# A change to a kernel

A Trainium2 kernel in Tile. Each change is traced through the code before it is run; then its result is given, and at the end why.

## The inputs

From the reference program:

~~~python
D_MODEL = 1024
BATCH = 1
SEQ = 1024
DEPTH = 1
DEC_BATCH = 8
DEC_SEQ = 1
PAST_LEN = 8192
PAGE_SIZE = 128
D_MIX = D_MODEL
D_GDN = D_MIX // 2
D_SGU = D_MIX - D_GDN
GDN_HEADS = 4
GDN_DK = D_GDN // GDN_HEADS
GDN_DV = D_GDN // GDN_HEADS
GDN_CHUNK = 64
CONV_W = 4
D_QKV = 3 * D_GDN
SGU_HEADS = 4
SGU_DH = D_SGU // SGU_HEADS
SGU_CHUNK = 128
D_FF = 4 * D_MODEL
D_PLE = 256
D_IN = D_QKV + D_GDN + 2 * GDN_HEADS + 2 * D_SGU
EPS = 1e-6
kernel_name = 'hybrid_gdn_chunkmlp_decode_step'
_first_inputs = setup_inputs
_narrow_inputs = setup_inputs
~~~

The reference program's inputs, by name, type and shape:

~~~text
x_prompt: float32 [1, 1024, 1024]
x_sample: float32 [8, 1, 1024]
state_conv: float32 [1, 8, 3, 1536]
state_gdn: float32 [1, 8, 4, 128, 128]
p_prompt: float32 [1, 1, 1024, 256]
p_sample: float32 [1, 8, 1, 256]
g_mix: float32 [1, 1024]
w_in: float32 [1, 1024, 3080]
w_conv: float32 [1, 4, 1536]
a_log: float32 [1, 4]
dt_bias: float32 [1, 4]
gdn_norm: float32 [1, 128]
sgu_ln_g: float32 [1, 512]
sgu_ln_b: float32 [1, 512]
w_s: float32 [1, 4, 128, 128]
b_s: float32 [1, 4, 128]
w_out: float32 [1, 1024, 1024]
g_ff: float32 [1, 1024]
w_up: float32 [1, 1024, 4096]
w_down: float32 [1, 4096, 1024]
g_ple: float32 [1, 1024]
w_ple: float32 [1, 256, 1024]
w_ple_gate: float32 [1, 1024, 1024]
g_final: float32 [1024]
~~~

## The kernel

This version passes the check below. Parts that the changes do not touch are left out, as marked.

~~~python
from contextlib import ExitStack
from itertools import islice
import concourse.bass as bass
import concourse.tile as tile
from concourse import mybir
from concourse._compat import with_exitstack
from concourse.masks import make_identity
F32 = mybir.dt.float32
F32R = mybir.dt.float32r
I32 = mybir.dt.int32
AF = mybir.ActivationFunctionType
ALU = mybir.AluOpType
PSUM = bass.MemoryType.PSUM
DRAM = bass.MemoryType.DRAM
P = 128
T = 1024
TS = 8
NT = T + TS
D = 1024
KD = D // P
NH = 4
NU = T // P
DPLE = 256
EPS = 1e-6
PRI = 1000
# ... lines 26 to 40 stand in the diff
CONV = 10
KK = 15.02
MRG = 2.32
INV = 49.38
RB_W = 10.0
ROW0 = 2.5
ROW = 2.5
FIN0 = 5.0
# ... lines 49 to 51 left out
LATE = 1
# ... lines 53 to 106 left out
):
    nc = tc.nc
    V, S, G, PE, SY = nc.vector, nc.scalar, nc.gpsimd, nc.tensor, nc.sync
    def pool(name, bufs=1, space=None, side=None):
        kw = {} if space is None else {"space": space}
        if side is not None:
            kw["side"] = side
        if space is not DRAM:
            kw["reuse_waits"] = "tile"
        return tc.tile_pool(name=name, bufs=bufs, **kw)
    cst = ctx.enter_context(pool("cst", side="right"))
    wst = ctx.enter_context(pool("wst", 1, side="right"))
    wsp = ctx.enter_context(pool("wsp", RING, side="right"))
    dram = ctx.enter_context(pool("dram", 1, DRAM))
    slx = ctx.enter_context(ExitStack())
# ... lines 122 to 124 left out
    ident = cst.tile([P, P], F32, name="ident")
    make_identity(nc, ident)
    ones = cst.tile([P, P], F32, name="ones")
    G.memset(ones, 1.0)
    def f32(ap):
        return ap.bitcast(F32)
    def split(dst_hi, dst_lo, src, hi_eng, lo_eng):
        if hi_eng is S:
            S.copy(dst_hi, src)
# ... lines 134 to 139 stand in the diff
    def form(src, hi_eng=S, lo_eng=V):
        hi = wsp.tile([P, 512], F32R, tag="whi", name="whi").rearrange("p (a b) -> p a b", a=4)
        lo = wsp.tile([P, 512], F32R, tag="wlo", name="wlo").rearrange("p (a b) -> p a b", a=4)
        if len(src.shape) == 4:
            a = src.shape[1]
            split(hi.rearrange("p (a c) b -> p a c b", a=a), lo.rearrange("p (a c) b -> p a c b", a=a), src, hi_eng, lo_eng)
        else:
            split(hi, lo, src, hi_eng, lo_eng)
        return hi, lo
    def load_w(src, lo_eng=V, prio=PRI, by_m=False):
        st = wst.tile([P, 1024], F32, tag="st", name="st")
        with tc.high_priority(prio):
            if by_m:
# ... lines 153 to 155 left out
                parts = [v[:, :, j, :] for j in range(2)]
            else:
                v = st.rearrange("p (a b) -> p a b", a=8)
                SY.dma_start(v, src)
                parts = [v[:, 4 * j : 4 * j + 4, :] for j in range(2)]
            return [form(x, lo_eng=lo_eng) for x in parts]
    def by_k(w, j):
        return [w[k // 4][j][:, k % 4, :] for k in range(KD)]
    gps = [None]
    def gemm_steps(whi, wlo, xs, evac, blocks=range(NB), sizes=BLK):
        nk = len(whi)
        for n in blocks:
            o, w = sizes[n]
            ps = gps[0].tile([P, BW], F32, tag="g", name="g")
            for k in range(nk):
                xh, xl = xs[k][0][:, o : o + w], xs[k][1][:, o : o + w]
                PE.matmul(ps[:, :w], lhsT=whi[k], rhs=xh, start=(k == 0), stop=False)
                PE.matmul(ps[:, :w], lhsT=wlo[k], rhs=xh, start=False, stop=False)
                PE.matmul(ps[:, :w], lhsT=whi[k], rhs=xl, start=False, stop=(k == nk - 1))
                if k == nk - 1:
                    with tc.high_priority(PRI):
                        evac(ps, n, o, w)
                yield 3 * w * 0.000425
    clock = [0.0]
    tasks = []
    def spawn(gen, delay=0.0):
        tasks.append([clock[0] + delay, gen])
# ... lines 183 to 189 left out
    def weave(main):
        for cost in main:
            clock[0] += cost
            wake()
# ... lines 194 to 208 left out
    def rsqrt_act(pl, out, a, tag):
# ... lines 210 to 214 left out
        V.scalar_tensor_tensor(t, in0=r, scalar=-0.5, in1=a, op0=ALU.mult, op1=ALU.mult)
        V.tensor_mul(t, t, r)
        V.scalar_tensor_tensor(out, in0=t, scalar=1.5, in1=r, op0=ALU.add, op1=ALU.mult)
    xfm_d = dram.tile([KD, P, NT], F32, name="xfm_d")
    row_d = dram.tile([16, 1152], F32, name="row_d")
    gc_d = dram.tile([NH, T], F32, name="gc_d")
    rb_d = dram.tile([NH, T], F32, name="rb_d")
    inv_d = dram.tile([2, NH, 4, NU, 32, 32], F32, name="inv_d")
    ck_d = dram.tile([NH, NU, P, 5, P], F32, name="ck_d")
# ... lines 224 to 230 stand in the diff
        ra1 = mix.enter_context(pool("ra1"))
        sr = mix.enter_context(pool("sr"))
        RA = [(ra1 if i < 8 else ra2).tile([P, NT], F32R, name=f"ra{i}") for i in range(16)]
        mc = mix.enter_context(pool("mc"))
        sm = mix.enter_context(pool("sm", 2))
        def pst(name, shape=(P, 512), tag="pp", bufs=PP):
            return pss.tile(list(shape), F32, tag=tag, bufs=bufs, name=name)
# ... lines 238 to 241 left out
        xt = []
        def load_x(c):
            tg, nb = (("kt", 1), ("vt", 1), ("dt", 1), ("va", 1), ("at", 2), ("at", 2), ("sf", 2), ("sf", 2), ("kp", 1))[c]
            t = sr.tile([P, NT], F32, tag=tg, bufs=nb, name="xt")[:, :D]
# ... lines 246 to 265 left out
        ps = prx.tile([P, 81], F32, tag="rB", bufs=1, name="vT")
        PE.transpose(ps, vrow, ident[:81, :81])
        V.tensor_copy(vec, ps)
        gmix, gff, gple, gfin = (vec[:, 8 * i : 8 * i + 8] for i in range(4))
# ... lines 270 to 272 left out
        G.affine_select(triu, ones, pattern=[[1, P]], compare_op=ALU.is_ge, fill=0.0, base=0, channel_multiplier=-1)
# ... lines 274 to 322 left out
        xs = [(RA[2 * k], RA[2 * k + 1]) for k in range(KD)]
# ... lines 324 to 326 left out
        pss = mix.enter_context(pool("pss", 1, PSUM))
# ... lines 328 to 423 left out
            def evac(ps, n, o, w):
                S.copy(pre[:, 3 + o : 3 + o + w], ps[:, :w])
# ... lines 426 to 446 left out
        gated = []
# ... lines 448 to 457 left out
            ssf = sm.tile([P, 2 * NU], F32, tag="ss", name="ssf")
# ... lines 459 to 490 left out
            at = sr.tile([P, T], F32, tag="at", bufs=2, name="at")
# ... lines 492 to 628 left out
                s2 = tn.tile([P, P], F32, tag="st", bufs=2, name="st")
# ... lines 630 to 647 left out
            f = sm.tile([P, NU], F32, tag="of", bufs=4, name="of")
# ... lines 649 to 654 left out
        def gdn_out(h, z):
# ... lines 656 to 660 left out
            for u0 in (0, 4):
                cs = slice(u0 * P, u0 * P + 512)
                o = tn.tile([P, 512], F32, tag="sq", bufs=2, name="oh")
                SY.dma_start(o, or_d[h, :, cs])
                with tc.high_priority(PRI):
                    V.tensor_mul(v3(o), v3(o), f[:, u0 : u0 + 4, None].to_broadcast([P, 4, P]))
                yield OUTW
                ps = transposes(o, 0, "oT")
                V.scalar_tensor_tensor(z[:, cs], in0=ps, scalar=gdnn, in1=z[:, cs], op0=ALU.mult, op1=ALU.mult)
                yield 1.0
# ... lines 671 to 678 stand in the diff
            at = yield from gdn_gates(h, kq)
            sf = yield from gdn_inverse(h, at)
            while len(scanned) < h or "values" not in gs[h]:
                yield 0.5
            yield from gdn_scan(h, gs[h], sf)
            scanned.append(h)
        def values(h, vf):
# ... lines 686 to 706 left out
            def evac(ps, n, o, w):
                S.activation(t[:, o : o + w], ps[:, :w], func)
# ... lines 709 to 809 left out
                vc = tn.tile([P, NH, P], F32, tag="sq", bufs=2, name="vc")
# ... lines 811 to 839 left out
            wsn = sr.tile([P, NT], F32, tag="at", bufs=2, name="wsn")[:, :512].rearrange("p (h s) -> p h s", h=NH)
# ... lines 841 to 868 left out
        us = []
# ... lines 870 to 889 left out
                    z = sr.tile([P, NT], F32, tag="at", bufs=2, name="z")
                yield from unit_to(z, AF.Silu)
                spawn(gdn_out(h, z), GO)
        with tc.manual_schedule(engines={mybir.EngineType.PE}):
# ... lines 894 to 896 left out
            for r4 in range(0, 32, 8):
                ub = sr.tile([P, 8, P], F32, tag="va", name="ub")
                SY.dma_start(ub, us_d[r4 : r4 + 8, :].partition_broadcast(P))
                sv3 = load_s0(r4 // TS)
                G.tensor_mul(sv3, sv3, egf[:, r4 : r4 + 8, None].to_broadcast([P, 8, P]))
                G.tensor_mul(ub, ub, kq_s[:, r4 : r4 + 8, 0:1].to_broadcast([P, 8, P]))
                G.tensor_add(sv3, sv3, ub)
# ... lines 904 to 917 stand in the diff
            out_plan = [out_src(half, m) for half in range(2) for m in range(4)]
            wq_out = [load_w(out_plan.pop(0), by_m=True)]
            def out_half(half, done):
                xs = [(RA[8 * half + 2 * k], RA[8 * half + 2 * k + 1]) for k in range(4)]
                sizes = QBLK if half else BLK
                for m in range(4):
                    ws = wq_out.pop(0)
# ... lines 925 to 932 left out
                    if half == 0:
                        for j in range(2):
                            yield from steps(j, range(NB))
                    else:
                        for tp in range(2):
                            for j in range(2):
                                yield from steps(j, (2 * tp, 2 * tp + 1))
                            done(m, tp)
# ... lines 941 to 966 stand in the diff
        weaving.__enter__()
# ... lines 968 to 1003 stand in the diff
            with tc.high_priority(PRI):
                ra = wst.tile([P, 2, 4, P], F32, tag="st", name="ra")
                rb = [tp.tile([P, 4, P], F32, tag="rb", bufs=4, name="rb") for _ in range(2)]
                a11, a22, a21, a12 = ra[:, 0], ra[:, 1], *rb
                for a, u, half in ((a11, 0, 0), (a22, 1, 1), (a21, 1, 0), (a12, 0, 1)):
                    SY.dma_start(a, up_quarter(2 * p + u, half))
            yield form(a11)
# ... lines 1011 to 1014 left out
            s2 = tp.tile([P, 4, P], F32, tag="sb", bufs=1, name="s2")
# ... lines 1016 to 1020 left out
            yield form(a12)
            s4 = tp.tile([P, 4, P], F32, tag="sa", bufs=1, name="s4")
            G.tensor_sub(s4, a12, s2)
            yield form(s4)
    def up_stage():
        source = up_forms()
        forms = [next(source) for _ in range(RING)]
        for p in range(16):
# ... lines 1029 to 1101 stand in the diff
    with tc.manual_schedule(engines={mybir.EngineType.PE}):
        spawn(up_rows())
# ... lines 1104 to 1231 stand in the diff
        y = y_prompt[0, c * P : (c + 1) * P, :] if c < NU else y_sample[:, 0, :]
        if a == 0:
            S.activation(yo[:r, 0:512], ps[:r], AF.Copy, scale=tok[:r, c : c + 1])
# ... lines 1235 to 1277 stand in the diff
                y_out(c, a, yt(c, a, pss, "s2"), tok, yo)
                yield YT
    gated = []
# ... lines 1281 to 1300 stand in the diff
                yo = wst.tile([P, D], F32, tag="st", name="yo")
            for a in range(2):
                y_out(c, a, yts[c, a], tok, yo)
_INS = [
    "x_prompt", "x_sample", "state_conv", "state_gdn", "p_prompt", "p_sample", "g_mix", "w_in", "w_conv", "a_log",
    "dt_bias", "gdn_norm", "sgu_ln_g", "sgu_ln_b", "w_s", "b_s", "w_out", "g_ff", "w_up", "w_down", "g_ple", "w_ple",
    "w_ple_gate", "g_final",
# ... lines 1308 to 1311 left out
def kernel(**inputs):
# ... lines 1313 to 1318 left out
    for name in _INS:
        a = _np.ascontiguousarray(inputs[name])
        arrays[f"in_{name}"] = a
        args.append(nc.dram_tensor(f"in_{name}", a.shape, mybir.dt.from_np(a.dtype), kind="ExternalInput").ap())
    for i, shape in enumerate(_OUTS):
        args.append(nc.dram_tensor(f"out_{i}", shape, F32, kind="ExternalOutput").ap())
# ... lines 1325 to 1328 left out
~~~

## The check

Each version is built for the chip and then run in the instruction-level simulator with its race detector on. The run must end, and the outputs must be finite and agree with the reference within bounds. A version can fail by a data race, a semaphore race, a deadlock, NaN or inf, wrong values, a read of memory that it has not written, or a refusal by the build. The simulator fills memory that was never written with NaN and refuses most reads of bytes that still belong to an earlier tile. Tile gives a tile its slot at its first write; tiles of one tag take their slots in the order in which the code first writes them, while other ready work may be reordered; a deadlock over slots is found when the kernel is built.

## Change 1, to the kernel above

~~~diff
--- before.py
+++ after.py
@@ -26,15 +26,15 @@
 BLK = [(0, 384), (384, 384), (768, 264)]
 BW = 384
 NB = len(BLK)
-HB = NT // 4
-QBLK = [(i * HB, HB) for i in range(4)]
-STEPS = (("P1", 0, "A", True), ("P4", 6, "C", True), ("P5", 3, "D", True), ("P6", 5, "A", False),
-         ("P7", 4, "B", True), ("P2", 2, "A", True), ("P3", 1, "D", False))
-FREE = [x[1] for x in STEPS]
+WT = (256, 260)
+QBLK = [(0, 256), (256, 256), (512, 260), (772, 260)]
+TOFF = (0, 256)
+STEPS = (("P1", "A", True), ("P4", "C", True), ("P5", "D", True), ("P6", "A", False),
+         ("P7", "B", True), ("P2", "A", True), ("P3", "D", False))
 TURN0 = [(0, 0), (1, 0), (0, 1), (2, 0), (1, 1), (2, 1)] + [(i, t) for i in range(3, 7) for t in range(2)]
 TURN = [(i, t) for i in range(7) for t in range(2)]
 RING = 4
-DBLK = (2, 2, 4, 4, 4, 4, 4, 4, 4)
+DSTEPS = (("P1", 0), ("P5", 4), ("P6", 5), ("P7", 6), ("P4", 3), ("P2", 1), ("P3", 2))
 PP = 3
 XF = 6
 HOP = 1.34
@@ -134,6 +134,14 @@
         else:
             hi_eng.tensor_copy(dst_hi, src)
         lo_eng.tensor_sub(dst_lo, src, f32(dst_hi))
+    def permuted(dst, src, o, w):
+        c = min(o + w, 768)
+        out = [(dst[:, o:c], src[:, o:c])] if o < c else []
+        if o + w > 768:
+            out.append((dst[:, 772:1028], src[:, 768:1024]))
+            out.append((dst[:, 512:1032].rearrange("p (a b) -> p a b", a=2)[:, :, 256:260],
+                        src[:, T:NT].rearrange("p (a b) -> p a b", a=2)))
+        return out
     def split_gain(dst, src, gain):
         S.activation(dst[0], src, AF.Copy, scale=gain)
         V.scalar_tensor_tensor(dst[1], in0=src, scalar=gain, in1=f32(dst[0]), op0=ALU.mult, op1=ALU.subtract)
@@ -224,7 +232,8 @@
     us_d = dram.tile([32, P], F32, name="us_d")
     or_d = dram.tile([NH, P, T], F32, name="or_d")
     vs_d = dram.tile([NH, P, NT], F32, name="vs_d")
-    h_d = dram.tile([32, P, 2, NT], F32, name="h_d")
+    f_d = dram.tile([4, 7, P, 8 * 258], F32, name="f_d")
+    x1_d = dram.tile([KD, P, NT], F32, name="x1_d")
     psx = ctx.enter_context(ExitStack())
     gps[0] = psx.enter_context(pool("psg", 6 - PP, PSUM))
     with ExitStack() as mix:
@@ -671,8 +680,8 @@
             while not x_used:
                 yield 0.5
             for o, w in BLK:
-                b = slice(o, o + w)
-                split(RA[8 + 2 * h][:, b], RA[9 + 2 * h][:, b], z[:, b], S, V)
+                for (hi, src), (lo, _) in zip(permuted(RA[8 + 2 * h], z, o, w), permuted(RA[9 + 2 * h], z, o, w)):
+                    split(hi, lo, src, S, V)
         def chain(h, kq):
             while not gated:
                 yield 0.5
@@ -904,14 +913,16 @@
                 SY.dma_start(gdn_sample[0, :, r4 // TS].rearrange("t k v -> k t v"), sv3)
             for o, w in BLK:
                 for h in range(NH):
-                    split(RA[2 * h][:, o : o + w], RA[2 * h + 1][:, o : o + w], us[h][:, o : o + w], S, V)
+                    for (hi, src), (lo, _) in zip(permuted(RA[2 * h], us[h], o, w), permuted(RA[2 * h + 1], us[h], o, w)):
+                        split(hi, lo, src, S, V)
             X1 = [sl.tile([P, NT], F32, tag="pre", bufs=2, name="x1") for _ in range(2)]
             for _ in range(2):
                 xk = sl.tile([P, 2, NT], F32, tag="kq", bufs=2, name="x1")
                 X1 += [xk[:, 0, :], xk[:, 1, :]]
             X1 += [sl.tile([P, NT], F32, tag="fo", bufs=2, name="x1") for _ in range(2)]
             for m in range(KD):
-                SY.dma_start(X1[m], xfm_d[m])
+                for dst, src in permuted(X1[m], xfm_d[m], 0, NT):
+                    SY.dma_start(dst, src)
             def out_src(half, m):
                 r0 = 512 * (1 - half)
                 return w_out[0, r0 : r0 + 512, :].rearrange("(k p) (j m c) -> m p k j c", p=P, j=2, c=P)[m]
@@ -941,26 +952,29 @@
             weave(out_half(0, None))
             drain()
         mix.close()
-        fst = ctx.enter_context(pool("fst"))
-        FB = fst.tile([P, 14, 8 * HB], F32R, name="fb")
-        Q = fst.tile([P, 8, HB], F32, name="q8")
+        fx = ExitStack()
+        fst = fx.enter_context(pool("fst"))
+        FB = [(fst.tile([P, 4, 4128], F32R, name="fb"), 3), (fst.tile([P, 3, 4128], F32R, name="fa"), 0)]
+        qst = fx.enter_context(pool("qst"))
+        Q = qst.tile([P, 8 * 260], F32, name="q8")
         def xform(k, tp):
-            H2 = HB // 2
-            cells = FB[:, 7 * tp : 7 * tp + 7, :]
+            w = WT[tp]
+            h2 = w // 2
             for s in range(2):
-                q = Q[:, 4 * s : 4 * s + 4, :].rearrange("p a (b c) -> p (a b) c", b=2)
+                q = Q[:, 1040 * s : 1040 * s + 8 * h2].rearrange("p (a b) -> p a b", a=8)
                 with tc.high_priority(2 * PRI):
-                    for i in range(2):
-                        x = X1[k + 4 * i][:, 2 * HB * tp : 2 * HB * tp + 2 * HB].rearrange("p (a b) -> p a b", a=2)
-                        S.activation(q[:, 2 * i : 2 * i + 2], x[:, :, H2 * s : H2 * s + H2],
-                                     AF.Copy, scale=gff[:, k + 4 * i : k + 4 * i + 1])
-                    G.tensor_sub(q[:, 4:6], q[:, 0:1].to_broadcast([P, 2, H2]), q[:, 1:3])
-                    G.tensor_sub(q[:, 6], q[:, 2], q[:, 4])
-                    G.tensor_sub(q[:, 7], q[:, 3], q[:, 6])
-                    hi = cells[:, :, HB * k + H2 * s : HB * k + H2 * s + H2]
-                    lo = cells[:, :, HB * (k + 4) + H2 * s : HB * (k + 4) + H2 * s + H2]
-                    S.copy(hi, q[:, 1:8])
-                    V.tensor_sub(lo, q[:, 1:8], f32(hi))
+                    for i, slots in ((0, q[:, 0:8:7]), (1, q[:, 5:7])):
+                        x = X1[k + 4 * i][:, 512 * tp : 512 * tp + 2 * w].rearrange("p (a b) -> p a b", a=2)
+                        S.activation(slots, x[:, :, h2 * s : h2 * s + h2], AF.Copy, scale=gff[:, k + 4 * i : k + 4 * i + 1])
+                    G.tensor_sub(q[:, 2:5:2], q[:, 7:8].to_broadcast([P, 2, h2]), q[:, 0:7:6])
+                    G.tensor_sub(q[:, 3], q[:, 6], q[:, 2])
+                    G.tensor_sub(q[:, 1], q[:, 5], q[:, 3])
+                    c0 = 2048 * tp + w * k + h2 * s
+                    for fb, i0 in FB[::-1]:
+                        hi, lo = fb[:, :, c0 : c0 + h2], fb[:, :, c0 + 4 * w : c0 + 4 * w + h2]
+                        qi = q[:, i0 : i0 + fb.shape[1]]
+                        S.copy(hi, qi)
+                        V.tensor_sub(lo, qi, f32(hi))
         def up_quarter(u, half):
             return w_up[0, 512 * half : 512 * half + 512, u * P : u * P + P].rearrange("(k p) m -> p k m", p=P)
         weaving = tc.manual_schedule(engines={mybir.EngineType.PE, mybir.EngineType.Pool})
@@ -968,36 +982,44 @@
         weave(out_half(1, xform))
     ra2x.close()
     psx.close()
-    x1p = ctx.enter_context(pool("x1p", side="right"))
-    rr = x1p.tile([P, NT], F32, name="rr")
-    def tok_stat(ss, power, chunks=range(NU + 1), more=None):
+    def chunk(v, c):
+        return v[:, :, 512:516] if c == NU else v[:, c // 2 % 2, TOFF[c // 4] + c % 2 * P : TOFF[c // 4] + c % 2 * P + P]
+    def tok_sums(ps, ss, chunks, more=None):
+        for c in chunks:
+            r = P if c < NU else TS
+            v = chunk(ss, c)
+            if c == NU:
+                s8 = tp.tile([P, 2, 4], F32, tag="s8", bufs=1, name="s8")
+                V.tensor_copy(s8, v)
+                v = s8.rearrange("p a b -> p (a b)")
+            PE.matmul(ps[:r, c : c + 1], lhsT=v, rhs=ones[:, 0:1], start=True, stop=not more)
+            if more:
+                PE.matmul(ps[:r, c : c + 1], lhsT=more[c], rhs=ones[:, 0:1], start=False, stop=True)
+    def tok_mean(tok, ps, chunks):
+        for c0 in sorted({c // 2 * 2 for c in chunks if c < NU}):
+            V.tensor_scalar(tok[:, c0 : c0 + 2], ps[:, c0 : c0 + 2], 1.0 / D, EPS, op0=ALU.mult, op1=ALU.add)
+        if NU in chunks:
+            V.tensor_scalar(tok[:TS, 8:9], ps[:TS, 8:9], 1.0 / D, EPS, op0=ALU.mult, op1=ALU.add)
+    def tok_stat(ss, chunks=range(NU + 1), more=None):
         ps = pss.tile([P, 16], F32, tag="s2", name="ms")
         tok = tp.tile([P, 9], F32, tag="tok", bufs=2, name="tok")
         V.memset(tok, 1.0)
-        for c in chunks:
-            r = P if c < NU else TS
-            PE.matmul(ps[:r, c : c + 1], lhsT=ss[:, c * P : c * P + r], rhs=ones[:, 0:1], start=True, stop=not more)
-            if more:
-                d = (c - more[1]) * P
-                PE.matmul(ps[:r, c : c + 1], lhsT=more[0][:, d : d + r], rhs=ones[:, 0:1], start=False, stop=True)
-        tok_power(tok, ps, power, chunks, more)
+        tok_sums(ps, ss, chunks, more)
+        tok_mean(tok, ps, chunks)
+        (rsqrt_act if more else rsqrt)(tp, tok[:, :], tok[:, :], "rp")
         return tok
-    def tok_power(tok, ps, power, chunks, fast=None):
-        c0, c1 = chunks[0], min(chunks[-1] + 1, NU)
-        V.tensor_scalar(tok[:, c0:c1], ps[:, c0:c1], 1.0 / D, EPS, op0=ALU.mult, op1=ALU.add)
-        if chunks[-1] == NU:
-            V.tensor_scalar(tok[:TS, 8:9], ps[:TS, 8:9], 1.0 / D, EPS, op0=ALU.mult, op1=ALU.add)
-        if power != 1:
-            (rsqrt_act if fast else rsqrt)(tp, tok[:, :], tok[:, :], "rp")
-    def row_stat(tok, out, i, ps):
+    def row_put(tok, i, ps):
         PE.transpose(ps[:9, :], tok, ident)
         row = tp.tile([9, P], F32, tag="row", bufs=1, name="row")
         V.tensor_copy(row, ps[:9, :])
         SY.dma_start(row_d[i : i + 1, :].rearrange("o (a b) -> (o a) b", a=9), row)
-        SY.dma_start(out, row_d[i, :NT].partition_broadcast(P))
+    def row_get(out, i):
+        for t in range(2):
+            SY.dma_start(out[:, :, TOFF[t] : TOFF[t] + 256],
+                         row_d[i, 512 * t : 512 * t + 512].rearrange("(a b) -> a b", a=2).partition_broadcast(P))
+        SY.dma_start(out[:, :, 512:516], row_d[i, T:NT].rearrange("(a b) -> a b", a=2).partition_broadcast(P))
     ust = ExitStack()
     tp = ust.enter_context(pool("ut", 2, side="right"))
-    th = ust.enter_context(pool("th", 2, side="right"))
     pu = ust.enter_context(pool("pu", 1, PSUM))
     def up_forms():
         for p in range(16):
@@ -1029,73 +1051,86 @@
             bank, u1, u2, u3 = {}, {}, {}, {}
             turn = TURN if p else TURN0
             for n, (i, t) in enumerate(turn):
-                name, f, b, first = STEPS[i]
+                name, b, first = STEPS[i]
                 wh, wl = forms[7 * p + i]
+                w = WT[t]
                 if first:
-                    bank[b, t] = pu.tile([P, 512], F32, tag=f"{b}{t}", name=b)[:, :HB]
+                    bank[b, t] = pu.tile([P, 512], F32, tag=f"{b}{t}", name=b)[:, :w]
                 ps = bank[b, t]
-                x = FB[:, 7 * t + f, :].rearrange("p (j k c) -> p j k c", j=2, c=HB)
+                fb, i0 = FB[i < 3]
+                x = fb[:, i - i0, 2048 * t : 2048 * t + 8 * w].rearrange("p (j k c) -> p j k c", j=2, c=w)
                 for k in range(4):
                     for j, (a, c) in enumerate(((wh, 0), (wl, 0), (wh, 1))):
                         PE.matmul(ps, lhsT=a[:, k, :], rhs=x[:, c, k, :], start=(first and k == 0 and j == 0),
                                   stop=(k == 3 and j == 2), skip_group_check=True)
                     if k < 3:
-                        yield 3 * HB * 0.000455
+                        yield 3 * w * 0.000455
                 if (i, t) not in turn[n + 1 :] and (i, 1 - t) not in turn[n + 1 :]:
-                    forms += [w for w in (next(source, None),) if w]
-                q = Q[:, 4 * t : 4 * t + 4, :]
+                    forms += [f for f in (next(source, None),) if f]
+                q = Q[:, 1024 * t : 1024 * t + 4 * w].rearrange("p (a b) -> p a b", a=4)
                 with tc.high_priority(PRI):
                     if name == "P1":
-                        u1[t] = tp.tile([P, HB], F32, tag="u1", name="u1")
+                        u1[t] = tp.tile([P, 260], F32, tag="u1", name="u1")[:, :w]
                         S.copy(u1[t], ps)
                     elif name == "P6":
-                        u2[t] = tp.tile([P, HB], F32, tag="u2", name="u2")
+                        u2[t] = tp.tile([P, 260], F32, tag="u2", name="u2")[:, :w]
                         S.copy(u2[t], ps)
                     elif name == "P7":
-                        u3[t] = tp.tile([P, HB], F32, tag="u3", name="u3")
+                        u3[t] = tp.tile([P, 260], F32, tag="u3", name="u3")[:, :w]
                         V.tensor_add(u3[t], u2[t], ps)
                         V.tensor_add(q[:, 2], u3[t], bank["D", t])
-                        V.tensor_add(q[:, 3], u3[t], bank["C", t])
+                        V.tensor_add(q[:, 1], u3[t], bank["C", t])
                     elif name == "P2":
-                        V.tensor_add(q[:, 1], u1[t], ps)
+                        V.tensor_add(q[:, 0], u1[t], ps)
                     elif name == "P3":
-                        V.tensor_add(q[:, 0], u2[t], ps)
-                if name == "P7":
-                    hidden(2 * p + 1, t, q[:, 2:4])
-                elif name == "P3":
-                    hidden(2 * p, t, q[:, 0:2])
-                yield 3 * HB * 0.000455
-    def hidden(u, t, q):
-        S.activation(q, q, AF.Relu)
-        hs = th.tile([P, 2, 2 * HB], F32R, tag="hs", name="hs")
-        v = hs.rearrange("p j (a b) -> p j a b", a=2)
-        S.activation(v[:, 0], q, AF.Square)
-        G.tensor_mul(q, q, q)
-        V.tensor_sub(v[:, 1], q, f32(v[:, 0]))
-        SY.dma_start(h_d[u, :, :, 2 * HB * t : 2 * HB * t + 2 * HB], f32(hs))
+                        V.tensor_add(q[:, 3], u2[t], ps)
+                if name in ("P7", "P3"):
+                    for func in (AF.Relu, AF.Square):
+                        v = q[:, 1:3] if name == "P7" else q[:, 0:4:3]
+                        S.activation(v, v, func)
+                if name == "P3":
+                    dforms(p, t, q)
+                yield 3 * w * 0.000455
+    def dforms(p, t, q):
+        w = WT[t]
+        tt = tp.tile([P, 4 * 260], F32, tag="tt", name="tt")[:, : 4 * w].rearrange("p (a b) -> p a b", a=4)
+        G.tensor_sub(tt[:, 1:4:2], q[:, 3:4].to_broadcast([P, 2, w]), q[:, 0:3:2])
+        G.tensor_sub(tt[:, 2], q[:, 2], tt[:, 1])
+        G.tensor_sub(tt[:, 0], q[:, 1], tt[:, 2])
+        c0 = 1024 * t + w * (p % 4)
+        SY.dma_start(f_d[p // 4, 0:3, :, c0 : c0 + w].rearrange("f p c -> p f c"), q[:, 0:3])
+        SY.dma_start(f_d[p // 4, 3:7, :, c0 : c0 + w].rearrange("f p c -> p f c"), tt)
     def up_rows():
         tok = tp.tile([P, 9], F32, tag="tok", bufs=2, name="tok")
         V.memset(tok, 1.0)
-        for o, w in ((0, 256), (256, 256), (512, 256), (768, 264)):
-            ss = tp.tile([P, 264], F32, tag="sq0", bufs=1, name="ssu")
-            S.activation(ss[:, :w], X1[0][:, o : o + w], AF.Square)
+        for m in range(KD):
+            SY.dma_start(x1_d[m], X1[m])
+            yield 3.0
+        for t in range(2):
+            w = 2 * WT[t]
+            b = slice(512 * t, 512 * t + w)
+            ss = tp.tile([P, 520], F32, tag="sq0", bufs=1, name="ssu")
+            S.activation(ss[:, :w], X1[0][:, b], AF.Square)
             for m in range(1, KD):
-                q = tp.tile([P, 264], F32, tag="sq1", bufs=1, name="qu")
-                S.activation(q[:, :w], X1[m][:, o : o + w], AF.Square)
+                q = tp.tile([P, 520], F32, tag="sq1", bufs=1, name="qu")
+                S.activation(q[:, :w], X1[m][:, b], AF.Square)
                 G.tensor_add(ss[:, :w], ss[:, :w], q[:, :w])
                 yield 5.0
             yield 5.0
             ps = pu.tile([P, 512], F32, tag="B0", name="ms")
-            chunks = range(o // P, (o + w + P - 1) // P)
-            for c in chunks:
-                r = P if c < NU else TS
-                PE.matmul(ps[:r, c : c + 1], lhsT=ss[:, c * P - o : c * P - o + r], rhs=ones[:, 0:1], start=True, stop=True)
+            v = ss[:, :w].rearrange("p (a b) -> p a b", a=2)
+            for c in range(4 * t, 4 * t + 4):
+                PE.matmul(ps[:, c : c + 1], lhsT=v[:, c // 2 % 2, c % 2 * P : c % 2 * P + P], rhs=ones[:, 0:1], start=True, stop=True)
+            if t:
+                s8 = tp.tile([P, 2, 4], F32, tag="s8", bufs=1, name="s8")
+                V.tensor_copy(s8, v[:, :, 256:260])
+                PE.matmul(ps[:TS, 8:9], lhsT=s8.rearrange("p a b -> p (a b)"), rhs=ones[:, 0:1], start=True, stop=True)
             with tc.high_priority(PRI):
-                tok_power(tok, ps, 1, chunks)
+                tok_mean(tok, ps, range(4 * t, 4 * t + 4 + t))
             yield 5.0
         V.reciprocal(tok, tok)
         yield ROW
-        row_stat(tok, rr, 1, pu.tile([P, 512], F32, tag="B0", name="msT")[:, :P])
+        row_put(tok, 1, pu.tile([P, 512], F32, tag="B0", name="msT")[:, :P])
     up = up_stage()
     weave(islice(up, 4 * len(TURN0)))
     weaving.__exit__(None, None, None)
@@ -1104,128 +1139,244 @@
         weave(up)
         drain()
     ust.close()
+    fx.close()
+    slx.close()
+    pacc = ctx.enter_context(pool("pacc", side="right"))
+    ACC = pacc.tile([P, 2, 2, 4, 516], F32, name="acc")
+    ss = pacc.tile([P, 2, 516], F32, name="ss")
+    sq = pacc.tile([P, 516], F32, name="sq")
+    dx = ExitStack()
+    dst = dx.enter_context(pool("dst", side="right"))
+    dac = dx.enter_context(pool("dac", side="right"))
+    psd = dx.enter_context(pool("psd", 8, PSUM))
+    acc = {"P1": ACC[:, 0, 0], "P6": ACC[:, 0, 1], "P7": ACC[:, 1, 0], "P5": ACC[:, 1, 1]}
+    for name in ("P4", "P2", "P3"):
+        acc[name] = dac.tile([P, 4, 516], F32, name=f"acc_{name}")
+    xst = ctx.enter_context(pool("xst"))
+    XS = {(ab, 0): [xst.tile([P, 4, 516], F32R, name="xs") for _ in range(2)] for ab in range(2)}
+    rr = xst.tile([P, 2, 516], F32, name="rr")
+    dlx = ExitStack()
+    dl = dlx.enter_context(pool("dl"))
+    HC = [None, [dl.tile([P, 2064], F32R, name="h1") for _ in range(2)]]
+    AC = {"A12": dl.tile([P, 2064], F32, name="a12")}
+    dl.tile([P, 1032], F32, name="gap")
+    for name in ("A22", "A21"):
+        AC[name] = dl.tile([P, 2064], F32, name=name.lower())
+    HC[0] = [dl.tile([P, 2064], F32R, name="h0") for _ in range(2)]
+    AC["A11"] = dl.tile([P, 2064], F32, name="a11")
+    raw = dl.tile([P, 2064], F32, name="raw")
+    seq = [(j, i) for j in range(4) for i in range(7)]
+    def load_raw(n):
+        if n < len(seq):
+            j, i = seq[n]
+            SY.dma_start(raw, f_d[j, DSTEPS[i][1]])
+    def split_raw(n):
+        if n < len(seq):
+            hi, lo = HC[n % 2]
+            with tc.high_priority(PRI):
+                for c in (slice(0, 1024), slice(1024, 2064)):
+                    S.copy(hi[:, c], raw[:, c])
+                    V.tensor_sub(lo[:, c], raw[:, c], f32(hi[:, c]))
+    def load_a(j, name):
+        s, half = int(name[2]) - 1, int(name[1]) - 1
+        src = w_down[0, 1024 * j : 1024 * j + 1024, :].rearrange("(k s p) m -> s p k m", s=2, p=P)[s]
+        with tc.high_priority(PRI):
+            SY.dma_start(AC[name][:, :2048].rearrange("p (k m) -> p k m", k=4), src[:, :, half * 512 : half * 512 + 512])
+    def a_of(name, p):
+        return AC[name][:, :2048].rearrange("p (k m) -> p k m", k=4)[:, :, p * P : p * P + P]
+    def down_forms():
+        for j in range(4):
+            sums = dst.tile([P, 4, 4, P], F32, tag="s", name="sums")
+            for name, _ in DSTEPS:
+                for p in range(4):
+                    with tc.high_priority(PRI):
+                        if name == "P5":
+                            G.tensor_add(sums[:, p], a_of("A21", p), a_of("A22", p))
+                        elif name == "P6":
+                            G.tensor_sub(sums[:, p], sums[:, p], a_of("A11", p))
+                        if name in ("P7", "P3"):
+                            f = dst.tile([P, 4, P], F32, tag="t", name="sd")
+                            G.tensor_sub(f, *((a_of("A21", p), a_of("A11", p)) if name == "P7" else (a_of("A12", p), sums[:, p])))
+                        else:
+                            f = {"P1": "A11", "P4": "A22", "P2": "A12"}.get(name)
+                            f = a_of(f, p) if f else sums[:, p]
+                        f = form(f)
+                    yield f
+    def x1_old(name, ab, nn):
+        v = AC[name].rearrange("p (a b) -> p a b", a=4)
+        for t in range(2):
+            SY.dma_start(v[:, :, TOFF[t] : TOFF[t] + WT[t]],
+                         x1_d[4 * ab : 4 * ab + 4, :, 512 * t + nn * WT[t] : 512 * t + (nn + 1) * WT[t]].rearrange("m p c -> p m c"))
+        return v
+    begun = set()
+    def finish(ab, nn, p, xo):
+        a = ACC[:, ab, nn, p]
+        V.tensor_mul(a, a, rr[:, nn])
+        G.tensor_add(a, a, xo[:, p])
+        if nn in begun:
+            S.activation(sq, a, AF.Square)
+            G.tensor_add(ss[:, nn], ss[:, nn], sq)
+        else:
+            begun.add(nn)
+            S.activation(ss[:, nn], a, AF.Square)
+    def gate_in(ab, nn, p):
+        m = p + 4 * ab
+        hi, lo = XS[ab, nn]
+        split_gain((hi[:, p], lo[:, p]), ACC[:, ab, nn, p], gple[:, m : m + 1])
+    def down():
+        load_raw(0)
+        load_a(0, "A11")
+        split_raw(0)
+        load_raw(1)
+        load_a(0, "A21")
+        load_a(0, "A22")
+        load_a(0, "A12")
+        row_get(rr, 1)
+        source = down_forms()
+        forms = [next(source) for _ in range(RING)]
+        xo = {}
+        for n, (j, i) in enumerate(seq):
+            name = DSTEPS[i][0]
+            split_raw(n + 1)
+            load_raw(n + 2)
+            hs = HC[n % 2]
+            end = j == 3
+            for p in range(4):
+                wh, wl = forms.pop(0)
+                for t in range(2):
+                    w = WT[t]
+                    ps = psd.tile([P, 512], F32, tag="d", name="d")[:, :w]
+                    xh, xl = (h[:, 1024 * t : 1024 * t + 4 * w].rearrange("p (k c) -> p k c", k=4) for h in hs)
+                    for k in range(4):
+                        PE.matmul(ps, lhsT=wh[:, k, :], rhs=xh[:, k, :], start=(k == 0), stop=False)
+                        PE.matmul(ps, lhsT=wl[:, k, :], rhs=xh[:, k, :], start=False, stop=False)
+                        PE.matmul(ps, lhsT=wh[:, k, :], rhs=xl[:, k, :], start=False, stop=(k == 3))
+                    to = {"P2": "P1", "P3": "P6"}.get(name, name) if end else name
+                    a = acc[to][:, p, TOFF[t] : TOFF[t] + w]
+                    with tc.high_priority(PRI):
+                        if j == 0:
+                            S.copy(a, ps)
+                        else:
+                            V.tensor_add(a, a, ps)
+                f = next(source, None)
+                if f:
+                    forms.append(f)
+                if end:
+                    def add(eng, x, y):
+                        eng.tensor_add(acc[x][:, p], acc[x][:, p], acc[y][:, p])
+                    if name == "P6":
+                        add(G, "P6", "P1")
+                        add(G, "P1", "P2")
+                    elif name == "P7":
+                        add(G, "P7", "P6")
+                        add(G, "P6", "P5")
+                        add(V, "P5", "P7")
+                        add(G, "P6", "P3")
+                    elif name == "P4":
+                        add(V, "P7", "P4")
+                        finish(1, 1, p, xo[1, 1])
+                    elif name == "P2":
+                        finish(1, 0, p, xo[1, 0])
+                        gate_in(1, 0, p)
+                    elif name == "P3":
+                        finish(0, 0, p, xo[0, 0])
+                        gate_in(0, 0, p)
+                yield 24 * 258 * 0.000455
+            if not end:
+                for name in {3: ("A11", "A21"), 4: ("A22",), 6: ("A12",)}.get(i, ()):
+                    load_a(j + 1, name)
+            elif i == 3:
+                xo[1, 1] = x1_old("A11", 1, 1)
+                xo[1, 0] = x1_old("A21", 1, 0)
+            elif i == 4:
+                xo[0, 0] = x1_old("A22", 0, 0)
+            elif i == 5:
+                xo[0, 1] = x1_old("A11", 0, 1)
+        for p in range(4):
+            finish(0, 1, p, xo[0, 1])
+    with tc.manual_schedule(engines={mybir.EngineType.PE, mybir.EngineType.SP}):
+        weave(down())
+    dx.close()
+    dlx.close()
+    gst = ctx.enter_context(pool("gst"))
+    XS.update({(ab, 1): [gst.tile([P, 4, 516], F32R, name="xs") for _ in range(2)] for ab in range(2)})
+    for p in range(4):
+        for ab in range(2):
+            gate_in(ab, 1, p)
     tp = ctx.enter_context(pool("tp", 3, side="right"))
     wst2 = ctx.enter_context(pool("wst2", side="right"))
-    ss = wst2.tile([P, NT], F32, name="ss")
     ty = ctx.enter_context(pool("ty", 1, side="right"))
     gps[0] = ctx.enter_context(pool("psg2", 4, PSUM))
     pss = ctx.enter_context(pool("pss2", 4, PSUM))
-    cells = [FB[:, 7 * t + f, :] for f in FREE for t in range(2)]
-    def cell(i):
-        v = cells[i].rearrange("p (j c) -> p j c", j=2)
-        return v[:, 0, :], v[:, 1, :]
-    def dn_src(u, n, i):
-        w = 1024 // n
-        return w_down[0, u * P : (u + n) * P, i * w : (i + 1) * w].rearrange("(k p) m -> p k m", p=P)
-    def gate_src(m):
-        return w_ple_gate[0, :, m * P : m * P + P].rearrange("(k p) m -> p k m", p=P)
-    U0 = [sum(DBLK[:i]) for i in range(len(DBLK))]
-    plan = [(dn_src(u, n, i), n) for u, n in zip(U0, DBLK) for i in range(n)] + [(gate_src(m), 8) for m in range(KD)] * 2
+    plan = [w_ple_gate[0, :, m * P : m * P + P].rearrange("(k p) m -> p k m", p=P) for m in range(KD)] * 2
     staged, ready = [], []
     def stage():
         n = len(staged)
         if n < len(plan):
-            src, a = plan[n]
-            st = (wst2 if n % 2 else wst).tile([P, 1024], F32, tag="st", name="st")
+            st = (wst2 if n % 2 else wst).tile([P, 8, P], F32, tag="st", name="st")
             with tc.high_priority(PRI):
-                SY.dma_start(st.rearrange("p (a b) -> p a b", a=a), src)
-            v = st.rearrange("p (a c b) -> p a c b", a=a, b=P)
-            if a == 8:
-                parts = [v[:, 4 * j : 4 * j + 4, 0, :] for j in range(2)]
-            else:
-                parts = [v[:, :, 4 * j // a : 4 * (j + 1) // a, :] for j in range(2)]
-            staged.append(parts)
+                SY.dma_start(st, plan[n])
+            staged.append(st)
     def halves():
         n = len(ready)
         if n < len(plan):
             with tc.high_priority(PRI):
-                ready.append([form(x) for x in staged[n]])
+                ready.append([form(staged[n][:, 4 * j : 4 * j + 4, :]) for j in range(2)])
+    stage()
+    stage()
+    halves()
     cur = [0]
     def next_w():
         halves()
         stage()
         cur[0] += 1
         return ready[cur[0] - 1]
-    def add_ss(m, b):
-        if m == 0:
-            S.activation(ss[:, b], X1[m][:, b], AF.Square)
-        else:
-            q = tp.tile([P, BW], F32, tag="q", name="q")
-            w = b.stop - b.start
-            S.activation(q[:, :w], X1[m][:, b], AF.Square)
-            G.tensor_add(ss[:, b], ss[:, b], q[:, :w])
-    xs = [cell((m + 8) % 12) for m in range(KD)]
-    HC = [cell(u % 12) for u in range(32)]
-    def load_h(u):
-        if u < 32:
-            SY.dma_start(f32(cells[u % 12]).rearrange("p (j c) -> p j c", j=2), h_d[u])
-    def down():
-        loaded = DBLK[0]
-        for u in range(loaded):
-            load_h(u)
-        for u0, nk in zip(U0, DBLK):
-            hs = HC[u0 : u0 + nk]
-            last = u0 + nk == 32
-            per = 4 // nk
-            for i in range(nk):
-                ws = next_w()
-                while loaded < u0 + nk + 4 * (i + 1) // nk:
-                    load_h(loaded)
-                    loaded += 1
-                for m in range(i * 2 * per, (i + 1) * 2 * per):
-                    wh, wl = ws[m // per % 2]
-                    def evd(ps, n, o, w):
-                        t = tp.tile([P, BW], F32, tag="t", name="t")
-                        V.tensor_mul(t[:, :w], ps[:, :w], rr[:, o : o + w])
-                        xv = X1[m][:, o : o + w]
-                        (V if last else G).tensor_add(xv, xv, t[:, :w])
-                        if last:
-                            split_gain((xs[m][0][:, o : o + w], xs[m][1][:, o : o + w]), xv, gple[:, m : m + 1])
-                            add_ss(m, slice(o, o + w))
-                    yield from gemm_steps([wh[:, k * per + m % per, :] for k in range(nk)],
-                                          [wl[:, k * per + m % per, :] for k in range(nk)], hs, evd)
-    with tc.manual_schedule(engines={mybir.EngineType.PE, mybir.EngineType.SP}):
-        stage()
-        stage()
-        halves()
-        weave(down())
-    wpl = [[half[:, :D] for half in cell(12 + k)] for k in range(2)]
+    wpl = [[gst.tile([P, D], F32R, name="wpl") for _ in range(2)] for k in range(2)]
     for k in range(2):
         st = ty.tile([P, D], F32, tag="yo", bufs=2, name="st")
         SY.dma_start(st, w_ple[0, k * P : (k + 1) * P, :])
-        split(wpl[k][0], wpl[k][1], st[:, :], S, V)
-    pp = [cell(4 + k) for k in range(2)]
+        split(wpl[k][0][:, :], wpl[k][1][:, :], st[:, :], S, V)
+    pp = [[gst.tile([P, 2, 516], F32R, name="pp") for _ in range(2)] for k in range(2)]
     pt = []
     for c0 in (0, 4, 8):
         t = ty.tile([P, 4, DPLE], F32, tag="yo", bufs=2, name="pt") if c0 < NU else ty.tile([TS, 1, DPLE], F32, tag="pt", bufs=1, name="pt")
         SY.dma_start(t, p_prompt[0, 0, c0 * P : c0 * P + 512, :].rearrange("(c p) d -> p c d", p=P) if c0 < NU else p_sample[0])
         pt += [t[:, c, :] for c in range(t.shape[1])]
     def p_in():
-        for n, (o, w) in enumerate(BLK):
+        for c in (0, 4, NU, 2, 6):
             for k in range(2):
                 ps = pss.tile([P, 512], F32, tag="s2", name="pT")
-                for c in range(o // P, (o + w + P - 1) // P):
-                    r = P if c < NU else TS
-                    PE.transpose(ps[:, c * P - o : c * P - o + r], pt[c][:, k * P : (k + 1) * P], ident[:r, :r])
-                S.copy(pp[k][0][:, o : o + w], ps[:, :w])
-                V.tensor_sub(pp[k][1][:, o : o + w], ps[:, :w], f32(pp[k][0][:, o : o + w]))
+                if c == NU:
+                    PE.transpose(ps[:, :TS], pt[c][:, k * P : (k + 1) * P], ident[:TS, :TS])
+                    dst = [chunk(h, c) for h in pp[k]]
+                    v = ps[:, :TS].rearrange("p (a b) -> p a b", a=2)
+                else:
+                    for a in range(2):
+                        PE.transpose(ps[:, a * P : a * P + P], pt[c + a][:, k * P : (k + 1) * P], ident)
+                    dst = [h[:, c // 2 % 2, TOFF[c // 4] : TOFF[c // 4] + 256] for h in pp[k]]
+                    v = ps[:, :256]
+                S.copy(dst[0], v)
+                V.tensor_sub(dst[1], v, f32(dst[0]))
                 yield PT
+    def blk(v, n):
+        return v[:, n % 2, TOFF[n // 2] : TOFF[n // 2] + WT[n // 2]]
+    def x_of(m, n):
+        return ACC[:, m // 4, n % 2, m % 4, TOFF[n // 2] : TOFF[n // 2] + WT[n // 2]]
     def emb(m, n):
-        o, w = BLK[n]
         c = slice(m * P, m * P + P)
-        ps = pss.tile([P, BW], F32, tag="s2", name="em")
+        ps = pss.tile([P, 512], F32, tag="s2", name="em")[:, : WT[n // 2]]
         for k in range(2):
-            (wh, wl), (xh, xl) = wpl[k], pp[k]
-            xh, xl = xh[:, o : o + w], xl[:, o : o + w]
-            PE.matmul(ps[:, :w], lhsT=wh[:, c], rhs=xh, start=(k == 0), stop=False)
-            PE.matmul(ps[:, :w], lhsT=wl[:, c], rhs=xh, start=False, stop=False)
-            PE.matmul(ps[:, :w], lhsT=wh[:, c], rhs=xl, start=False, stop=(k == 1))
+            wh, wl = wpl[k]
+            xh, xl = (blk(h, n) for h in pp[k])
+            PE.matmul(ps, lhsT=wh[:, c], rhs=xh, start=(k == 0), stop=False)
+            PE.matmul(ps, lhsT=wl[:, c], rhs=xh, start=False, stop=False)
+            PE.matmul(ps, lhsT=wh[:, c], rhs=xl, start=False, stop=(k == 1))
         return ps
     def yt(c, a, pl, tag):
         r = P if c < NU else TS
         ps = pl.tile([P, 512], F32, tag=tag, name="yT")
         for j in range(4):
-            PE.transpose(ps[:r, j * P : j * P + P], X1[a * 4 + j][:, c * P : c * P + r], ident)
+            PE.transpose(ps[:r, j * P : j * P + P], x8[:, a, j] if c == NU else chunk(ACC[:, a, :, j], c), ident)
         return ps
     def y_out(c, a, ps, tok, yo):
         r = P if c < NU else TS
@@ -1235,43 +1386,59 @@
         else:
             V.tensor_scalar_mul(yo[:r, 512:], ps[:r], tok[:r, c : c + 1])
         SY.dma_start(y[:, a * 512 : a * 512 + 512], yo[:r, a * 512 : a * 512 + 512])
-    def gate_units(blocks, last, q7):
+    def gate_units(blocks, q7=None):
         for m in range(KD):
-            def evg(ps, n, o, w, m=m):
-                b = slice(o, o + w)
-                t = tp.tile([P, BW], F32, tag="t", name="t")
-                V.tensor_mul(t[:, :w], ps[:, :w], rr[:, b])
-                S.activation(t[:, :w], t[:, :w], AF.Sigmoid)
-                V.tensor_mul(t[:, :w], t[:, :w], emb(m, n)[:, :w])
-                xv = X1[m][:, b]
-                (V if last else G).tensor_add(xv, xv, t[:, :w])
-                if last and m == KD - 1:
-                    q7.append(tp.tile([P, BW], F32, tag="q", name="q"))
-                    S.activation(q7[0][:, :w], xv, AF.Square)
+            def evg(ps, n, m=m):
+                w = WT[n // 2]
+                t = tp.tile([P, 260], F32, tag="t", name="t")[:, :w]
+                V.tensor_mul(t, ps, blk(rr, n))
+                S.activation(t, t, AF.Sigmoid)
+                V.tensor_mul(t, t, emb(m, n))
+                xv = x_of(m, n)
+                (V if q7 else G).tensor_add(xv, xv, t)
+                if q7 and m == KD - 1:
+                    S.activation(q7[0][:, n // 2, :w], xv, AF.Square)
                     V.tensor_scalar_mul(xv, xv, gfin[:, m : m + 1])
                 else:
-                    add_ss(m, b)
+                    if m == 0:
+                        S.activation(blk(ss, n), xv, AF.Square)
+                    else:
+                        q = tp.tile([P, 260], F32, tag="q", name="q")[:, :w]
+                        S.activation(q, xv, AF.Square)
+                        G.tensor_add(blk(ss, n), blk(ss, n), q)
                     S.activation(xv, xv, AF.Copy, scale=gfin[:, m : m + 1])
-            def evac(*a, evg=evg):
-                if rowed:
-                    evg(*a)
-                else:
-                    held.append(lambda: evg(*a))
-            w = next_w()
-            yield from gemm_steps(by_k(w, 0), by_k(w, 1), xs, evac, blocks)
+            ws = next_w()
+            for n in blocks:
+                w = WT[n // 2]
+                ps = gps[0].tile([P, 512], F32, tag="g", name="g")[:, :w]
+                for k in range(KD):
+                    wh, wl = (h[:, k % 4, :] for h in ws[k // 4])
+                    xh, xl = (h[:, k % 4, TOFF[n // 2] : TOFF[n // 2] + w] for h in XS[k // 4, n % 2])
+                    PE.matmul(ps, lhsT=wh, rhs=xh, start=(k == 0), stop=False)
+                    PE.matmul(ps, lhsT=wl, rhs=xh, start=False, stop=False)
+                    PE.matmul(ps, lhsT=wh, rhs=xl, start=False, stop=(k == KD - 1))
+                    if k == KD - 1:
+                        with tc.high_priority(PRI):
+                            if rowed:
+                                evg(ps, n)
+                            else:
+                                held.append(lambda ps=ps, n=n, evg=evg: evg(ps, n))
+                    yield 3 * w * 0.000455
     held, rowed = [], []
     def rows():
-        tok = tok_stat(ss, -0.5)
+        tok = tok_stat(ss)
         yield ROW
-        row_stat(tok, rr, 2, pss.tile([P, P], F32, tag="s2", name="msT"))
+        row_put(tok, 2, pss.tile([P, P], F32, tag="s2", name="msT"))
+        row_get(rr, 2)
         rowed.append(1)
         for ev in held:
             ev()
-    def first_out(c1):
-        tok = tok_stat(ss, -0.5, range(c1))
+    first, second = (0, 1, 4, 5), (2, 3, 6, 7, NU)
+    def first_out():
+        tok = tok_stat(ss, first)
         yield FIN
-        for c in range(c1):
-            while c >= c1 - LATE and not gated:
+        for c in first:
+            while c == first[-1] and not gated:
                 yield 0.5
             yo = ty.tile([P, D], F32, tag="yo", bufs=2, name="yo")
             for a in range(2):
@@ -1281,20 +1448,29 @@
     with tc.manual_schedule(engines={mybir.EngineType.PE}):
         spawn(p_in(), PT)
         spawn(rows(), ROW0)
-        weave(gate_units((0, 1), False, None))
-        c0 = BLK[2][0] // P
-        spawn(first_out(c0), FIN0)
-        q7 = []
-        weave(gate_units((2,), True, q7))
+        weave(gate_units((0, 2)))
+        spawn(first_out(), FIN0)
+        q7 = tp.tile([P, 2, 260], F32, tag="q7", bufs=1, name="q7")
+        q8 = tp.tile([P, 2, 4], F32, tag="q8", bufs=1, name="q8")
+        V.memset(q8, 0.0)
+        weave(gate_units((1, 3), [q7]))
         gated.append(1)
+        V.tensor_copy(q8[:, 1, :], q7[:, 1, 256:260])
+        more = {c: q7[:, c // 4, c % 2 * P : c % 2 * P + P] for c in second[:4]}
+        more[NU] = q8.rearrange("p a b -> p (a b)")
+        x8 = tp.tile([P, 2, 4, 8], F32, tag="x8", bufs=1, name="x8")
+        for a in range(2):
+            V.tensor_copy(x8[:, a].rearrange("p j (n b) -> p n j b", n=2), ACC[:, a, :, :, 512:516])
         yts = {}
         drain()
-        for c in range(c0, NU + 1):
-            yts[c, 0] = yt(c, 0, gps[0], "g")
-        tok = tok_stat(ss, -0.5, range(c0, NU + 1), (q7[0], c0))
-        for c in range(c0, NU + 1):
+        for c in second:
+            if len(yts) < 4:
+                yts[c, 0] = yt(c, 0, gps[0], "g")
+        tok = tok_stat(ss, second, more)
+        for n, c in enumerate(second):
+            if (c, 0) not in yts:
+                yts[c, 0] = yt(c, 0, gps[0], "g")
             yts[c, 1] = yt(c, 1, pss, "s2")
-        for c in range(c0, NU + 1):
             if c < NU:
                 yo = ty.tile([P, D], F32, tag="yo", bufs=2, name="yo")
             else:
~~~

### Trace

1. Hunks in order.
 - Constants: QBLK becomes 256/256/260/260; STEPS loses its cell index; DSTEPS is new.
 - `permuted` is new and is used for RA splits and X1 loads. `h_d` is replaced by `f_d` and `x1_d`.
 - FB becomes two tiles (fb 4 cells, fa 3), Q is flat, `xform` is rewritten.
 - Token statistics are split into sums, mean, put and get. The up stage gains `dforms`; `up_rows` also stores X1.
 - The down stage becomes a seven-product scheme with ACC, HC, AC, XS and 8 PSUM tiles. The gate and output stages read ACC by `chunk` and `x_of`.

2. `permuted`. Positions are 0:512 identity, 512:772 = tokens 512:768 plus samples 0:4, 772:1032 = tokens 768:1024 plus samples 4:8. For (0,384), c=384: one piece. For (384,384), c=768: one piece. For (768,264), c=768 and `o < c` is false, so two pieces: 772:1028, and the pair view `[:, :, 256:260]`, i.e. 512+256 and 772+256. Every position 0..1031 is written once. `out_half` then walks positions only, so BLK and QBLK both cover 1032.

3. `xform` algebra. `q[:, 0:8:7]` gives q0=B11, q7=B12; `q[:, 5:7]` gives B21, B22. `q[:, 2:5:2]` gives q2=B12-B11=T1, q4=B12-B22=-T3; q3=B22-T1=T2; q1=B21-T2=-T4. The steps read cell i: P1 B11, P4 -T4, P5 T1, P6 T2, P7 -T3, P2 B21, P3 B22. `FB[i < 3]` is fa for 0..2 and fb with i0=3 for 3..6. Correct. Columns: t=1, c0=2048+260k+130s, the lo half 1040 further, last end 2048+2080=4128, the tile's width.

4. Outputs of the up stage. Bank A holds P1 then P6 on top, so u2=P1+P6. At P7: q2=u3+P5=C22, q1=u3+P4=C21. P2: q0=P1+P2=C11. P3: D holds P5+P3, q3=u2+D=C12. Relu and Square act on `q[:, 1:3]` at P7 and `q[:, 0:4:3]` at P3, so all four are done before `dforms`. Q slices 0:1024 and 1024:2064 fit 2080.

5. `dforms`. B11=q0, B21=q1, B22=q2, B12=q3. tt1=T1, tt3=-T3, tt2=q2-T1=T2, tt0=q1-T2=-T4. `f_d` rows are 0 B11, 1 B21, 2 B22, 3 -T4, 4 T1, 5 T2, 6 -T3, and DSTEPS picks exactly these. Column end at t=1, p%4=3: 1024+780+260=2064=8*258. The weight view `(k s p)` has unit 2k+s at row 256k+128s, matching u=2p+s.

6. Weight forms in `down_forms`: P1 A11; P5 A21+A22; P6 that minus A11; P7 A21-A11 against -T3; P4 A22 against -T4; P2 A12; P3 A12-S2. Signs agree with the additions. Could a reload of A11 at the end of i=3 overtake a reader? Forms run four ahead, so by then P4's forms are emitted and A11's users P1, P6, P7 lie behind. A22 reloads after i=4 (users P5, P4), A12 after i=6. P1 forms of j+1 are drawn during i=6, after the A11 load. Ordered by emission, hence by the tracked dependencies.

7. Double buffer, n=0: `split_raw(1)` writes HC[1], `load_raw(2)` refills raw. n=14: `split_raw(15)` overwrites HC[1], whose matmuls at n=13 are already emitted. n=27: both guards stop at 28. SP is held to emission order, and each load waits only for earlier-emitted work, so no cycle arises.

8. Final combination, j=3. P6+=P1 gives U1, then P1+=P2 partial; the last P2 goes straight into P1 by `to`. P7+=P6 gives U2; P6+=P5; P5+=P7 gives C22; P6+=P3 partial, last P3 into P6. P7+=P4 gives C21. `finish` order (1,1), (1,0), (0,0), (0,1) follows completion. `xo[0,1]` reuses A11 after i=5, and the reader of `xo[1,1]` was emitted at i=4. `begun` makes the first write to `ss[:, nn]` an activation. X1 rows come from `x1_d`, stored in `up_rows` before `slx.close()`.

9. Slots: `XS`, `h1`, `h0`, `wpl`, `pp` repeat a name without a tag in bufs=1 pools. Do they share one slot? If an explicit name served as the tag, the second `xs` would wait on the first, which the gate still needs: a deadlock. The printed lines do not show the builder's treatment of explicit names. Layout evidence: with separate slots and fb's pool starting at 0, XS+rr+h1+a12+gap is 37152+16512+8256+4128=66048, exactly the end of fb; then A22, A21, h0 add 33024: 99072. The `gap` tile fits separate slots. This stays a risk, not a finding.

10. PSUM: `psd` takes 8 one-bank tiles after `psx` and `ust` close; it closes before psg2 and pss2 take 4+4. Each group begins with `start=(k == 0)`. GpSimd's new operands are all SBUF, as the Trainium skill's PSUM page requires.

11. Statistics. `tok_sums` for (0,1,4,5) writes those columns, and `tok_mean` reads pairs {0,4}; the second set reads {2,6} and NU. `tok` is memset to 1 first. Sample tokens: q8 half 0 is zero because block 2 put its square in ss; half 1 comes from q7 256:260. Both memset and copy precede `more[NU]`.

12. Tail. Five second chunks, four "g" slots: `if len(yts) < 4` leaves NU for the loop, after earlier `y_out` calls free slots. x8 is copied after the last gfin scaling. `emb` for n=2 needs `p_in` chunks 4 and NU, steps 3 to 6 of ten; block 2 ends near 5.6 µs of clock. PT stands in left-out lines; the order (0, 4, NU, 2, 6) puts the needed chunks first.

13. Weighing. The algebra, indices, reloads and banks all close. Two points rest on unprinted facts: default tags (deadlock) and PT (unwritten read). The riskiest new access is AC reloaded under live forms, closed by `{3: ("A11", "A21"), 4: ("A22",), 6: ("A12",)}`. The forecast is a pass, with deadlock the chief alternative.

Verdict before the run: it passes the check (chance of passing: 70 in 100).

### Result

The version deadlocked.

~~~text
DeadlockException: Deadlock detected!
Tile st_15109 (needed by I-15110, InstDMACopy from kernel.py::1318) is waiting for a slot of tag 'st' (without tag= or offset=, a tile's tag is its name) of pool 'wst' (bufs=1); all of that tag's slots are held by st_15065.
Tile h0_11060 (needed by I-11068, InstTensorTensor from kernel.py::1179) is waiting for a slot of tag 'h0' (without tag= or offset=, a tile's tag is its name) of pool 'dl' (bufs=1); all of that tag's slots are held by h0_11059.
If the tiles on a line above must be live at the same time, raise bufs= for their tag or give some of them another tag.
[cut]
~~~

## Trying a fix

Step 9 named it as a risk. The line on `h0_11060` confirms it: the name is the tag, `dl` has bufs=1, and `h0_11059` holds the slot. `h1`, `xs`, `wpl` and `pp` repeat likewise. Each live tile needs its own name; the `st_15109` line is likely downstream.

~~~diff
--- before.py
+++ after.py
@@ -1154,14 +1154,14 @@
         acc[name] = dac.tile([P, 4, 516], F32, name=f"acc_{name}")
     xst = ctx.enter_context(pool("xst"))
-    XS = {(ab, 0): [xst.tile([P, 4, 516], F32R, name="xs") for _ in range(2)] for ab in range(2)}
+    XS = {(ab, 0): [xst.tile([P, 4, 516], F32R, name=f"xs{ab}{i}") for i in range(2)] for ab in range(2)}
     rr = xst.tile([P, 2, 516], F32, name="rr")
     dlx = ExitStack()
     dl = dlx.enter_context(pool("dl"))
-    HC = [None, [dl.tile([P, 2064], F32R, name="h1") for _ in range(2)]]
+    HC = [None, [dl.tile([P, 2064], F32R, name=f"h1{i}") for i in range(2)]]
     AC = {"A12": dl.tile([P, 2064], F32, name="a12")}
     dl.tile([P, 1032], F32, name="gap")
     for name in ("A22", "A21"):
         AC[name] = dl.tile([P, 2064], F32, name=name.lower())
-    HC[0] = [dl.tile([P, 2064], F32R, name="h0") for _ in range(2)]
+    HC[0] = [dl.tile([P, 2064], F32R, name=f"h0{i}") for i in range(2)]
     AC["A11"] = dl.tile([P, 2064], F32, name="a11")
     raw = dl.tile([P, 2064], F32, name="raw")
@@ -1300,5 +1300,5 @@
     dlx.close()
     gst = ctx.enter_context(pool("gst"))
-    XS.update({(ab, 1): [gst.tile([P, 4, 516], F32R, name="xs") for _ in range(2)] for ab in range(2)})
+    XS.update({(ab, 1): [gst.tile([P, 4, 516], F32R, name=f"xs{ab}{i}") for i in range(2)] for ab in range(2)})
     for p in range(4):
         for ab in range(2):
@@ -1332,10 +1332,10 @@
         cur[0] += 1
         return ready[cur[0] - 1]
-    wpl = [[gst.tile([P, D], F32R, name="wpl") for _ in range(2)] for k in range(2)]
+    wpl = [[gst.tile([P, D], F32R, name=f"wpl{k}{i}") for i in range(2)] for k in range(2)]
     for k in range(2):
         st = ty.tile([P, D], F32, tag="yo", bufs=2, name="st")
         SY.dma_start(st, w_ple[0, k * P : (k + 1) * P, :])
         split(wpl[k][0][:, :], wpl[k][1][:, :], st[:, :], S, V)
-    pp = [[gst.tile([P, 2, 516], F32R, name="pp") for _ in range(2)] for k in range(2)]
+    pp = [[gst.tile([P, 2, 516], F32R, name=f"pp{k}{i}") for i in range(2)] for k in range(2)]
     pt = []
     for c0 in (0, 4, 8):
~~~

Every high and low tile that must stay live now has its own slot, so neither `h0` nor a sibling waits for its partner. The cost is space: `xst` holds 37152 bytes per partition and `dl` 78432, beside about 95000 in the printed right-side pools. That leaves little of the roughly 208 KiB usable, though the `gap` layout was counted this way. A build refusal, or a fault behind the deadlock, is the main risk; a pass is likelier. Chance of passing: 72 in 100.

The patched version passed the check.

The pass confirms that the shared slots were the deadlock, and that the `st` line was downstream of them; a chip run was not made. The patch cures the fault, adds no order and gives up only space. "Each live tile needs its own name" is too strong: a shared tag with `bufs=2` would serve the `h0` pair as well. No rename was run alone, so the need for each one is not proven.

## Why change 1 failed

The message states the rule: without tag= or offset=, a tile's tag is its name. In `split_raw(0)`, `V.tensor_sub(lo[:, c], raw[:, c], f32(hi[:, c]))` is lo's first write and also a reader of hi, so it waits for a slot that it must itself help to free. Before the change, hi/lo pairs kept in two tiles had distinct names (`name=f"ra{i}"`) or distinct tags (`tag="whi"`, `tag="wlo"`).

On a chip. The build stops while the instructions are being ordered, so no program exists and nothing reaches a chip.

The trace in hindsight. Step 9 asked the deciding question and named the deadlock that would follow, but it set "Layout evidence: with separate slots" against it and left it "a risk, not a finding". Its sum recounts correctly (66048, then 99072), but bytes that line up show what the layout was meant to be, not what the allocator grants. Placing the start of fb's pool at 0 was also assumed.

The printed code pointed the other way. Tiles meant to coexist have distinct names (`name=f"acc_{name}"`), and elsewhere a shared tag carries bufs, as in `tag="rb", bufs=4`.

The step spelled out the deadlock only for `xs` and never followed `h0` through `split_raw(0)`. So step 7's "no cycle arises" is false: it checked loads and reuse but not lo's first slot. Step 13 counted default tags among its "unprinted facts", yet it forecast a pass over that open point and named the `AC` reloads, not the hi/lo tiles, as the riskiest new access.

Step 13's other doubt, the timing of `p_in` against `emb`, concerns lines that the patched version keeps, and that version passed.

To carry over. When a change makes several tiles of one pool under the same name, with no tag=, offset= or bufs= of their own, they share that pool's `bufs` slots: in a bufs=1 pool, one slot. Check whether a tile that finds no slot free has its first write before, or in, the last use of the tile whose slot it needs, as in a hi/lo split.
